# A change to a kernel

A Trainium2 kernel in raw Bass. Each change is traced through the code before it is run; then its result is given, and at the end why.

## The inputs

From the reference program:

~~~python
D_MODEL = 1024
BATCH = 1
SEQ = 512
DEPTH = 1
CHUNK = 64
QBLK = 128
MEM_LEN = 256
EPS = 1e-6
POOL_WIDTH = D_MODEL // 4
POOL_GROUPS = 4
POOL_GDIM = POOL_WIDTH // POOL_GROUPS
POOL_WINDOWS = (2, 4, 8, 16)
RWKV_WIDTH = D_MODEL // 4
RWKV_HEAD = 64
RWKV_HEADS = RWKV_WIDTH // RWKV_HEAD
D_DECAY_LORA = 64
D_AAA_LORA = 64
D_GATE_LORA = 128
RWKV_COLS = 3 * RWKV_WIDTH + D_DECAY_LORA + D_AAA_LORA + D_GATE_LORA
RWKV_SPLITS = tuple(int(i) for i in np.cumsum(
    [RWKV_WIDTH, RWKV_WIDTH, RWKV_WIDTH, D_DECAY_LORA, D_AAA_LORA]))
RWKV_GN_EPS = 64e-5
DIFF_WIDTH = D_MODEL // 2
DIFF_HEADS = 4
DIFF_VDIM = DIFF_WIDTH // DIFF_HEADS
DIFF_QK = DIFF_VDIM // 2
DIFF_COLS = 3 * DIFF_WIDTH
P_IN = POOL_WIDTH + RWKV_COLS + DIFF_COLS
XA_HEADS = 4
XA_HEAD = D_MODEL // XA_HEADS
D_FF = 2816
CONV_W = 3
F32 = jnp.float32
SGU_CHUNK = 128
SGU_GROUPS = 4
SGU_GROUP_DIM = 128
SGU_WIDTH = SGU_GROUPS * SGU_GROUP_DIM
N_HEADS = 8
HEAD_DIM = 64
IDX_HEADS = 8
IDX_DIM = 64
def setup_inputs(seed=0):
    out = dict(first_inputs(seed))
    for name, value in second_inputs(seed + 1).items():
        if name != "x":
            out[name + "_2"] = value
    for name, value in third_inputs(seed + 2).items():
        if name != "x":
            out[name + "_3"] = value
    return out
def setup_inputs(seed=0):
    import zlib
    import numpy as np
    out = dict(_drawn_inputs(seed))
    spreads = {}
    factors = {'xa_norm_g': 4.752, 'mem_norm_g': 3.297, 'xa_q_norm': 3.771, 'xa_k_norm': 4.059}
    for name, (base, spread) in spreads.items():
        noise = np.random.default_rng([zlib.crc32(name.encode()), seed]).standard_normal(out[name].shape)
        drawn = base * np.exp(spread * noise) if base else spread * noise
        out[name] = __import__('jax').numpy.asarray(drawn.astype(out[name].dtype))
    for name, factor in factors.items():
        out[name] = (out[name] * factor).astype(out[name].dtype)
    return out
~~~

## The kernel

This version passes the check below. Parts that the changes do not touch are left out, as marked.

~~~python
from contextlib import ExitStack, contextmanager
import math
import numpy as np
import concourse.bass as bass
from concourse import mybir
F32 = mybir.dt.float32
F32R = mybir.dt.float32r
ALU = mybir.AluOpType
ACT = mybir.ActivationFunctionType
AX = mybir.AxisListType.X
P = 128
D = 1024
KT = D // P
S = 512
# ... lines 15 to 22 left out
HD = 64
# ... lines 24 to 135 left out
        at = slice(j * D // of, (j + 1) * D // of)
        ins = self.nc.scalar.activation(self.hi[:, n % PARTS, at], self.ring[:, n % SLOTS, at], ACT.Copy)
# ... lines 138 to 143 left out
        at = slice(j * D // of, (j + 1) * D // of)
        ins = eng.tensor_tensor(self.lo[:, n % PARTS, at], self.ring[:, n % SLOTS, at], self.hi[:, n % PARTS, at].bitcast(F32), ALU.subtract)
# ... lines 146 to 169 left out
    def __init__(self, K, ctx, steps, rows, shape, norm=None, parts=ROW_PARTS, at=None, split=0):
        self.parts, self.split = parts, split
        self.norm, self.tiles = norm, shape[0] if len(shape) > 1 else 1
        self.nc, self.slabs, self.rows, self.steps, self.n0 = K.nc, K.slabs, rows, steps, K.slabs.n
# ... lines 174 to 232 left out
    nc.tensor.matmul(to, lhsT[0], rhs[0], start=start, stop=False)
    nc.tensor.matmul(to, lhsT[0], rhs[1], start=False, stop=False)
    return nc.tensor.matmul(to, lhsT[1], rhs[0], start=False, stop=stop)
def exact_hi(nc, to, lhsT, rhs, start):
    nc.tensor.matmul(to, lhsT[0], rhs[0], start=start, stop=False)
    nc.tensor.matmul(to, lhsT[1], rhs[0], start=False, stop=False)
def warm(K, bank, count, cols=512):
# ... lines 240 to 248 left out
class Core:
# ... lines 250 to 257 left out
        self.xn = ctx.enter_context(nc.sbuf_tensor("xn", [P, KT, T3], F32))
# ... lines 259 to 285 left out
    def pick(self, h, n, rows=8):
        return self.ident[0:rows, h:h + 1].to_broadcast((rows, n))
    def buf(self, ctx, name, shape, dtype=F32):
        self.count += 1
        return ctx.enter_context(self.nc.sbuf_tensor(f"{name}_{self.count}", shape, dtype))
    def next_at(self):
        return -(-self.nc.sbuf_base // WORD) * WORD
    def over(self, name, shape, at):
        return self.nc.alloc_sbuf_tensor_at(name, shape, F32R, offset=at)
# ... lines 295 to 299 left out
        both = ctx.enter_context(self.nc.sbuf_tensor(f"{name}_{self.count}", [P, skipped // 4 + 2 * words], F32R))
# ... lines 301 to 305 left out
    rows = space[:, 0:math.prod(shape[:-1]) * pitch].rearrange("p (r n) -> p r n", n=pitch)[:, :, 0:shape[-1]]
# ... lines 307 to 311 left out
    arrived, set_up = K.sem("inputs_arrived"), K.sem("eps_set")
# ... lines 313 to 334 left out
    def __init__(self, K, ctx, src, dst, gain, cols, arrived=None):
        self.arrived = arrived
        self.K, self.src, self.dst, self.gain, (self.lo, self.hi) = K, src, dst, gain, cols
# ... lines 338 to 341 left out
        self.squared, self.added, self.summed, self.rooted, self.inverted, self.spread, self.normed = (
            K.sem(n) for n in ("squared", "added", "summed", "rooted", "inverted", "spread", "normed"))
# ... lines 344 to 346 left out
        K, nc = self.K, self.K.nc
# ... lines 348 to 352 left out
        for rows, a, b in self.lots:
            nc.scalar.activation(self.rstd[0:rows, a:b], K.ps[0:rows, 3 + a:3 + b, 0], ACT.Sqrt, bias=K.eps_col[0:rows, :], scale=1.0 / D).then_inc(self.rooted, 1)
    def tensor(self, pe):
        K, nc = self.K, self.K.nc
# ... lines 357 to 366 left out
        K, nc = self.K, self.K.nc
# ... lines 368 to 383 left out
def norm_stage(K, src, dst, gain, cols, transfers=None):
# ... lines 385 to 402 left out
def residual_norm(K, ctx, gain, cols, arrived=None):
# ... lines 404 to 407 left out
        self.before = filled_before
# ... lines 409 to 415 left out
    def products(self, pe, product, drained=None):
# ... lines 417 to 450 left out
        to, lhsT, rhs = K.ps[:, b, 0:cols], cut(feed.slab(i), b * P, (b + 1) * P), feed.acts(i)
# ... lines 452 to 458 left out
    def __init__(self, K, ctx, gain, n, scale=None, known=False, arrived=None, src=None, like=None, apart=False, at=OPERAND_AT):
        self.K, self.n, self.arrived, self.bias = K, n, arrived, K.eps_col
        self.src = src or (lambda k: K.h[:, k, 0:n])
# ... lines 462 to 468 left out
        self.scale = scale if scale is not None else K.buf(ctx, "norm_scale", [P, n])[:]
# ... lines 470 to 478 left out
        K = self.K
        self.gain, self.split, self.known, self.before = gain, split, known, None
        self.hi_ready, self.lo_ready = K.sem("normed_hi_ready"), K.sem("normed_lo_ready")
        self.squared, self.added, self.summed, self.rooted, self.inverted, self.spread, self.scaled = (
            K.sem(f"norm_{name}") for name in ("squared", "added", "summed", "rooted", "inverted", "spread", "scaled"))
    def come_from(self, before):
        self.split, self.before = True, before
# ... lines 486 to 495 left out
        self.K.nc.vector.scalar_tensor_tensor(out=self.lo[:, k], in0=self.shaped(self.src(k)), scalar=self.K.vec(self.gain, k),
                                              in1=self.hi[:, k].bitcast(F32), op0=ALU.mult, op1=ALU.subtract).then_inc(self.lo_ready, 1)
# ... lines 498 to 509 left out
        K = self.K
# ... lines 511 to 515 left out
        K = self.K
        act.wait_ge(self.summed, 1)
        for rows, a, b in self.lots:
# ... lines 519 to 521 left out
        for rows, a, b in self.lots:
            self.K.nc.vector.reciprocal(self.rstd[0:rows, a:b], self.rstd[0:rows, a:b]).then_inc(self.inverted, 1)
    def spreads(self, pe):
        K = self.K
# ... lines 526 to 531 left out
        K = self.K
# ... lines 533 to 544 left out
        self.K.nc.vector.scalar_tensor_tensor(out=self.lo[:, k, META:T3], in0=self.h[:, k, 0:S], scalar=self.gains.both[:, k:k + 1],
                                              in1=self.hi[:, k, META:T3].bitcast(F32), op0=ALU.mult, op1=ALU.subtract).then_inc(self.lo_ready, 1)
# ... lines 547 to 572 left out
        self.K, self.ins, self.meta = K, ins, K.xn[:, :, 0:META]
        self.both, self.weight = (K.buf(ctx, f"carried_{n}", [P, KT]) for n in ("gains", "weight"))
# ... lines 575 to 577 left out
        K, nc = self.K, self.K.nc
        last = K.vec_all("norm_f_g_2")
# ... lines 580 to 588 left out
        self.K, self.h, self.to, self.rows, self.factor = K, K.h, K.xn, rows, factor
        self.total = rows.total[:, META:T3]
        self.rstd = K.buf(ctx, "last_rstd", [P, 4])
        self.scale = factor[:, META:T3]
        self.squared, self.added, self.summed, self.rooted, self.inverted, self.spread, self.kept, self.gained, self.normed = (
            K.sem(f"last_{n}") for n in ("squared", "added", "summed", "rooted", "inverted", "spread", "kept", "gained", "normed"))
# ... lines 595 to 639 left out
    def __init__(self, K, rows, name, tiles, banks, behind=0, early=False, first=0):
        self.K, self.nc, self.slabs, self.rows, self.tiles, self.count = K, K.nc, K.slabs, rows, tiles, tiles + behind
# ... lines 642 to 648 left out
        self.drained = K.sem(f"{name}_drained")
# ... lines 650 to 661 left out
    def product(self, pe, i, at=None, beside=None):
        slabs, rows, n = self.slabs, self.rows, self.n0 + i
        at = self.tile(i) if at is None else at
# ... lines 665 to 687 left out
        n, last = self.n0 + i, KT // 2 - 1
# ... lines 689 to 701 left out
        rows, slabs = self.rows, self.slabs
# ... lines 703 to 723 left out
        rows, slabs = self.rows, self.slabs
# ... lines 725 to 744 left out
    def __init__(self, K, ctx, name, rows, ups, downs, parts=None):
# ... lines 746 to 758 left out
        slabs, rows, nc = self.slabs, self.rows, self.nc
# ... lines 760 to 804 left out
    def add_residual(self, dve, cols, then=None):
# ... lines 806 to 831 left out
        self.K, self.then = K, then
# ... lines 833 to 843 left out
        feed, then = self.feed, self.then
# ... lines 845 to 855 left out
        K, feed, then = self.K, self.feed, self.then
# ... lines 857 to 866 left out
        self.K, self.minus_lambda, self.ins = K, minus_lambda, ins
# ... lines 868 to 1245 left out
def rwkv_chunk_stage(K, V, tok, out, ins):
# ... lines 1247 to 1251 left out
    PAIRS, LOTS = 2, 4
    with ExitStack() as local:
        masks_in = K.buf(local, "rwkv_masks", [P, 3 * CH + 2])
        spare = K.xn[:].rearrange("p k t -> p (k t)")
# ... lines 1256 to 1264 left out
        arrived, zeroed, b_zeroed, a_zeroed, unit_set, chain, a_ready, b_ready, r_ready, placed, ak_masked, rb_masked, w_filled, w_out, zh_filled, turned_h, zh_out, invh_out, dh_filled, low_out, low_ready, x_filled = (K.sem(f"rwkv_{n}") for n in (
# ... lines 1266 to 1268 left out
        z_filled, z_out, turned, inv_out, d_filled, d_added = ([K.sem(f"rwkv_{n}_{lot}") for lot in range(LOTS)] for n in (
# ... lines 1270 to 1523 left out
def rwkv_scan_stage(K, V, tok, mats, y, memory):
# ... lines 1525 to 1529 left out
    with ExitStack() as local:
# ... lines 1531 to 1535 left out
        u_filled, u_ready, s_filled, s_ready, y_filled, y_out, chain, cleared = (K.sem(n) for n in (
# ... lines 1537 to 1690 left out
def head_norm_stage(K, groups, beside, jobs, tile_rows, tile_count):
# ... lines 1692 to 1699 left out
    def shares(n):
        full, rest, heads = tokens[n] // P, tokens[n] % P, groups[n][1]
        return [(P, 0, full * heads)] * (full > 0) + [(rest, full * heads, (full + 1) * heads)] * (rest > 0)
    with ExitStack() as local:
# ... lines 1704 to 1716 left out
        turned, even_out, odd_out = K.sem("tok_turned"), K.sem("tok_even_out"), K.sem("tok_odd_out")
# ... lines 1718 to 1723 left out
        def take(e, n):
            src, place, t0, k = lots[n]
            e.wait_ge(turned, n + 1)
# ... lines 1727 to 1734 left out
        with K.stage() as block:
            @block.tensor
            def _(pe):
                def turn(n):
# ... lines 1739 to 1743 left out
                    last.then_inc(turned, 1)
                def sums(n):
                    tiles, heads, _, _ = groups[n]
# ... lines 1747 to 1757 left out
                def spreads(n):
                    heads = groups[n][1]
# ... lines 1760 to 1839 left out
def attention_stage(K, units, rows, scores, value, place, bias=None, diagonal=None, parts=1, ramp=False, minus_lambda=None, width=HD, value_rows=None, first=None, late=None, woven=None, paired=False, depth=2):
# ... lines 1841 to 1855 left out
    with ExitStack() as local:
# ... lines 1857 to 1862 left out
        padded, spread, scored, maxed, exped, inverted, p_ready, turned, pT_out, o_filled, o_out, chain = (K.sem(n) for n in (
# ... lines 1864 to 1874 left out
        with K.stage() as block:
# ... lines 1876 to 1879 left out
            def _(pe):
                def score(u):
                    keys = units[u][2] * rows
# ... lines 1883 to 1891 left out
                def transposes(u):
# ... lines 1893 to 1903 left out
                    last.then_inc(turned, 1)
# ... lines 1905 to 1934 left out
            def _(dve):
                link = Chain(dve, chain)
                def maxima(u):
                    keys = units[u][2] * rows
# ... lines 1939 to 1960 left out
                def joins(u):
                    keys = units[u][2] * rows
                    dve.wait_ge(inverted, parts * (u + 1))
                    pp = p[0:rows, u % KEEP]
                    nc.vector.scalar_tensor_tensor(out=pp[:, 0, 0:keys], in0=pp[:, 1, 0:keys], scalar=stat[0:rows, u % KEEP, 1, 3:4],
                                                   in1=pp[:, 0, 0:keys], op0=ALU.mult, op1=ALU.add).then_inc(p_ready, 1)
# ... lines 1967 to 1980 left out
            def _(act):
                def exps(u):
                    keys = units[u][2] * rows
                    if u >= KEEP:
                        act.wait_ge(turned, u - KEEP + 1)
# ... lines 1986 to 1990 left out
                def turned_out(u):
                    kt = units[u][2]
                    act.wait_ge(turned, u + 1)
# ... lines 1994 to 2020 left out
            def _(pool):
# ... lines 2022 to 2025 left out
                for u in range(U):
                    keys = units[u][2] * rows
# ... lines 2028 to 2030 left out
                    if parts == 1:
                        nc.gpsimd.tensor_scalar(pp[:, 0, 0:keys], pp[:, 0, 0:keys], inv, None, ALU.mult).then_inc(p_ready, 1)
                    else:
                        nc.gpsimd.tensor_scalar(factors[0:rows, u % KEEP, :], K.ident[0:rows, 0:rows], inv, None, ALU.mult).then_inc(spread, 1)
def mixer_1(K, y, ins):
    nc = K.nc
    with ExitStack() as mix:
        z = K.buf(mix, "rwkv_z", [P, 8, 1 + S])
        with ExitStack() as rec:
# ... lines 2040 to 2043 left out
            with ExitStack() as early:
# ... lines 2045 to 2051 left out
                with ExitStack() as att:
# ... lines 2053 to 2057 left out
                    def scores(unit, part, lo, hi, to):
# ... lines 2059 to 2071 left out
            spare = z[:].rearrange("p k t -> p (k t)")
# ... lines 2073 to 2204 left out
def cross_attention(K, rows, o, k, v, ins):
    nc = K.nc
    with ExitStack() as xa:
# ... lines 2208 to 2210 left out
        def scores(unit, part, lo, hi, to):
# ... lines 2212 to 2219 left out
def conv_ffn_1(K, rows, y, then):
    nc = K.nc
    with ExitStack() as local:
# ... lines 2223 to 2229 left out
        conv, gelu, chain, multiplied = (K.sem(n) for n in ("conv_done", "gelu_done", "conv_chain", "ffn_multiplied"))
# ... lines 2231 to 2308 left out
class Sgu:
    def __init__(self, K, ctx, u, vg, b, tables, ins):
        self.K, self.u, self.vg, self.b, self.ins = K, u, vg, b, ins
# ... lines 2312 to 2319 left out
    def take_moments(self, dve, link, c):
        nc, stats, moments = self.K.nc, self.stats, self.moments
        link(nc.vector.bn_stats(stats[:, c, :], self.vg[:, c, :]))
# ... lines 2323 to 2334 left out
    def centre(self, dve, c):
        nc, vg = self.K.nc, self.vg
        nc.vector.tensor_scalar(vg[:, c, :], vg[:, c, :], self.moments[:, c, 0:1], self.stats[:, c, 2:3], ALU.subtract, ALU.mult).then_inc(self.centred, 1)
    def gain(self, pool, c):
        nc, vg = self.K.nc, self.vg
        pool.wait_ge(self.centred, c + 1)
# ... lines 2341 to 2351 stand in the diff
    for n in range(3 * heads):
        lanes[LOGITS + n // 2].append(("logit", n))
    for n, i in enumerate(ROT):
        lanes[i].append(("rot", n))
    lanes[ROT[0]].append(("weights", 0))
    for g in range(4):
        lanes[19 + (g + 1) // 2].append(("mix", g))
    line = [lane for group in lanes for lane in group]
    place = {lane: n for n, lane in enumerate(line)}
    table, part, relu = spare[:, 0:2, :], spare[:, 2:4, :], spare[:, 4:6, :]
    wide_w = spare[:, 6, :]
    with ExitStack() as local:
# ... lines 2364 to 2372 stand in the diff
        def lane_bank(lane):
            return K.ps[:, 6 + place[lane] % 2, :]
        def free(e, lane):
            if place[lane] < 2:
                e.wait_ge(rows.scaled, 1)
                return
# ... lines 2379 to 2385 stand in the diff
            @block.sync
            def _(sp):
                sp.dma_start(table[:, 0, :], ins["c_cos"]).then_inc(arrived, 16)
                sp.dma_start(table[:, 1, :], ins["c_sin"]).then_inc(arrived, 16)
                sp.dma_start(causal[:], ins["c_causal"]).then_inc(arrived, 16)
                sgu.load(sp)
                cols.sync(sp)
            @block.tensor
            def _(pe):
                def lane_work(lane):
# ... lines 2396 to 2398 left out
                    if kind == "rot":
                        x, size = roped_tiles[n]
                        pe.wait_ge(arrived, 48)
                        pe.wait_ge(drained, 1 + n)
                        nc.tensor.matmul(to[0:size], K.rot[0:size, 0:size], x, start=True, stop=True).then_inc(turned, 1)
                    elif kind == "weights":
                        pe.wait_ge(weights_in, 1)
                        for i in range(4):
# ... lines 2407 to 2416 stand in the diff
                            last = nc.tensor.matmul(to[:, c * P:(c + 1) * P], vg[:, c, n * P:(n + 1) * P], sgu.w[:, n, :], start=True, stop=True)
                        last.then_inc(mix_filled, 1)
                for i in range(SLABS):
                    def beside(kt, i=i):
                        at = {1: 0, 3: 1, 5: 2, 7: 3}.get(kt, 9)
# ... lines 2422 to 2432 left out
                    if VG <= j < KK:
                        pe.wait_ge(taken, j - VG + 1)
# ... lines 2435 to 2438 left out
            def _(act):
                def take(to, j, filled, first, func):
# ... lines 2441 to 2444 left out
                    nc.scalar.activation(to[:, j - first, :], K.ps[:, bank(j), :], func, scale=rows.rstd[:, j - first:j - first + 1]).then_inc(taken, 1)
                cols.start_hi(act)
                for i in range(SLABS):
                    for kind, n in lanes[i]:
                        if kind == "weights":
                            act.wait_ge(weights_turned, 1)
                            nc.scalar.activation(wi[:].rearrange("p i h -> p (i h)"), lane_bank((kind, n))[:, 0:32], ACT.Copy,
                                                 scale=float(64.0 ** -0.5 * 8.0 ** -0.5)).then_inc(weights_out, 1)
                        if kind == "logit":
                            act.wait_ge(logit_filled, n + 1)
                            if n >= 2:
                                act.wait_ge(summed, n - 1)
                            nc.scalar.activation(relu[:, n % 2, 0:keys(n)], lane_bank((kind, n))[:, 0:keys(n)], ACT.Relu).then_inc(relued, 1)
# ... lines 2458 to 2471 stand in the diff
                    if UU < i <= UU + 4:
                        t = i - UU - 1
                        act.wait_ge(drained, UU - 4 + t + 1)
                        nc.scalar.activation(u[:, t, :], u[:, t, :], ACT.Gelu_apprx_tanh).then_inc(gelu_done, 1)
# ... lines 2476 to 2478 left out
            def _(dve):
                link = Chain(dve, chain)
                def rope(n):
                    x, size = roped_tiles[n]
                    dve.wait_ge(cos_done, n + 1)
                    dve.wait_ge(rot_out, n + 1)
                    nc.vector.tensor_tensor(x, x, part[0:size, n % 2, :], ALU.add).then_inc(roped, 1)
                cols.start_lo(dve)
                dve.wait_ge(arrived, 48)
                for i in range(SLABS):
                    for kind, n in lanes[i]:
                        src = lane_bank((kind, n))
                        if kind == "rot":
                            size = roped_tiles[n][1]
                            dve.wait_ge(turned, n + 1)
                            if n >= 2:
# ... lines 2495 to 2508 stand in the diff
                                dve.wait_ge(summed, n + 1)
                                link(nc.vector.tensor_tensor(sc[:, row * P:], sc[:, row * P:], causal[:], ALU.add))
                        elif kind == "mix":
                            dve.wait_ge(mix_filled, n + 1)
                            dve.wait_ge(roped, len(roped_tiles))
                            if n >= 2:
                                dve.wait_ge(multiplied, n - 1)
                            nc.vector.tensor_tensor(part[:, n % 2, :], src, sgu.b[:, n, :], ALU.add).then_inc(mix_out, 1)
                    if not (VG <= i < KK or i >= VV):
                        cols.done(dve, i)
# ... lines 2519 to 2525 stand in the diff
                            to = qi[:, i - QI, :] if i < VG else k[:, i - KK, :] if i < QQ else u[:, i - UU, :]
                            nc.vector.tensor_tensor(to, src, rows.scale, ALU.mult).then_inc(drained, 1)
                    cols.ahead_lo(dve, i)
                    for kind, n in lanes[i]:
                        if kind == "rot":
                            rope(n)
                    if 9 <= i < 13:
                        dve.wait_ge(taken, i - 8)
                        sgu.take_moments(dve, link, i - 9)
                    if i == 13:
                        sgu.invert(dve, link)
                    if 14 <= i < 18:
# ... lines 2538 to 2563 stand in the diff
                    nc.gpsimd.tensor_tensor(u[:, g, :], u[:, g, :], part[:, g % 2, :], ALU.mult).then_inc(multiplied, 1)
LATE_GATES = 2
def gates_select_stage(K, rows, gate, scores, mask, spare, ins):
    nc = K.nc
    TILES, ROUNDS, SHORT = 16, TOPK // 8, 6
    above, equal, work = spare[:, 0, :], spare[:, 1, :], spare[:, 2, :]
    with ExitStack() as local:
# ... lines 2571 to 2574 left out
        one = spare[:, 3, :]
        drained = cols.drained
        arrived, chain = K.sem("causal_arrived"), K.sem("select_chain")
        with K.stage() as block:
# ... lines 2579 to 2602 left out
            def _(dve):
                link = Chain(dve, chain)
                def choose(i, n):
                    sc, wk = scores[i][:], work[:, 0:(i + 1) * P]
# ... lines 2607 to 2609 left out
                def keep(i):
                    keys = (i + 1) * P
                    sc, wk, last = scores[i][:], work[:, 0:keys], top[:, 7:8]
                    link(nc.vector.tensor_scalar(above[:, 0:keys], sc, last, 0.0, ALU.is_gt, ALU.add, accum_out=count[:, 0:1]))
                    link(nc.vector.tensor_scalar(equal[:, 0:keys], sc, last, None, ALU.is_equal))
                    link(nc.vector.tensor_scalar(count[:, 1:2], count[:, 0:1], -1.0, float(TOPK), ALU.mult, ALU.add))
                    link(nc.vector.tensor_tensor_scan(wk, one[:, 0:keys], equal[:, 0:keys], 0.0, ALU.mult, ALU.add))
                    link(nc.vector.scalar_tensor_tensor(out=wk, in0=wk, scalar=count[:, 1:2], in1=equal[:, 0:keys], op0=ALU.is_le, op1=ALU.mult))
                    link(nc.vector.tensor_tensor(wk, wk, above[:, 0:keys], ALU.add))
                    link(nc.vector.tensor_scalar(mask[:, i, 0:keys], wk, -NEG, NEG, ALU.mult, ALU.add))
# ... lines 2620 to 2631 left out
class WovenMerge:
# ... lines 2633 to 2676 left out
    def vector(self, dve, n):
        if n < self.KS:
            dve.wait_ge(self.hi_ready, n + 1)
            self.K.nc.vector.tensor_tensor(self.lo[:, n], self.x[:, n, :], self.hi[:, n].bitcast(F32), ALU.subtract).then_inc(self.lo_ready, 1)
# ... lines 2681 to 2729 left out
class Network2:
    TILES = FF2 // P
    def __init__(self, K, ctx, gains):
# ... lines 2733 to 2735 left out
        self.out = Residual(K, lambda j: K.xn[:, j, 0:S], KT, rows, parts)
# ... lines 2737 to 2780 left out
def block_2_mixer(K, rows, y, ins):
    with ExitStack() as mix:
        yb, u = y[:, 0:4, :], y[:, 4:8, :]
        q, v, k, k_odd, qi = (K.buf(mix, n, [P, 4, S]) for n in ("dsa_q", "dsa_v", "dsa_k", "dsa_k_odd", "index_q"))
        wi = K.buf(mix, "index_weights", [P, 4, 8])
        more = K.buf(mix, "branch_gates", [P, 4, S])
# ... lines 2787 to 2800 stand in the diff
                h, i, _ = unit
                return K.nc.tensor.matmul(to, q[:, h // 2, i * P:(i + 1) * P], (k, k_odd)[h % 2][:, h // 2, lo:hi], start=True, stop=True)
            attention_stage(K, [(h, i, i + 1) for h in range(8) for i in range(4)], P, part_scores,
                            lambda h, t, d: v[:, t, h * HD:(h + 1) * HD],
                            lambda unit, d: yb[:, unit[0] // 2, unit[1] * P:(unit[1] + 1) * P],
                            bias=lambda unit: mask[:, unit[1], 0:unit[2] * P], paired=True, depth=3,
                            woven=WovenMerge(K, rows, u, gate, lambda m: K.xn[:, m, 0:S]))
        merge_stage(K, yb, gate, lambda m: K.xn[:, m, 0:S])
# ... lines 2809 to 2840 left out
class Rates:
    def __init__(self, K, ctx, heads, x, e, keep):
        self.K, self.heads, self.x, self.e, self.keep = K, heads, x, e, keep
# ... lines 2844 to 2846 left out
    def exponents(self, dve, link):
        K, nc, x, e, heads = self.K, self.K.nc, self.x, self.e, self.heads
        link(nc.vector.tensor_scalar(x[:, 0, :], heads[:, 0, :], K.vec("fgt_bias_3")[0:8, :], None, ALU.add))
        link(nc.vector.tensor_scalar(x[:, 1, :], heads[:, 2, :], K.vec("gdn_dt_bias_3")[0:8, :], None, ALU.add))
        link(nc.vector.tensor_scalar(e, x, -1.0, None, ALU.mult))
        nc.vector.tensor_tensor(e, e, x, ALU.min).then_inc(self.e_ready, 1)
    def sums(self, dve, link):
        nc, x, e, heads = self.K.nc, self.x, self.e, self.heads
# ... lines 2855 to 2858 left out
        nc.vector.tensor_tensor_scan(heads[:, 0, :], heads[:, 3, :], x[:, 0, :], 0.0, ALU.mult, ALU.add).then_inc(self.f_summed, 1)
# ... lines 2860 to 2863 left out
        nc.vector.tensor_tensor_scan(heads[:, 2, :], self.keep, x[:, 1, :], 0.0, ALU.mult, ALU.add).then_inc(self.summed, 1)
# ... lines 2865 to 2871 left out
    def decays(self, act):
        nc, heads = self.K.nc, self.heads
# ... lines 2874 to 2876 left out
def mix_in_3_stage(K, network, fq, fk, fv, gin, wide_heads, causal, scale, factor, ins):
# ... lines 2878 to 2880 left out
    (arrived, padded, ones_set, conv, done, chain, raw_ready, squared, summed, rooted, inverted, normed, turned, turned_out, q_drained, q_scaled, rows_arrived, zeroed) = (K.sem(n) for n in (
        "tables_arrived", "fox_padded", "fox_zeroed", "gdn_conv_done", "gdn_silu_done", "mix3_chain", "heads_raw", "gdn_squared", "gdn_summed",
        "gdn_rooted", "gdn_inverted", "gdn_normed", "fv_turned", "fv_out", "fox_q_drained", "fox_q_scaled", "fox_rows_arrived", "fox_k_zeroed"))
    with ExitStack() as local:
# ... lines 2885 to 2891 left out
        heads = wide_heads[0:8]
# ... lines 2893 to 2899 left out
        with K.stage() as block:
            @block.sync
            def _(sp):
# ... lines 2903 to 2910 left out
                for h in range(FOX_HEADS):
                    row = (1 - h % 2) * HD
                    sp.dma_start(fk[row:row + 1, h, :], heads[h:h + 1, 0, :]).then_inc(rows_arrived, 16)
# ... lines 2914 to 2917 left out
            def _(pe):
# ... lines 2919 to 2926 left out
                def turns(f):
# ... lines 2928 to 2934 left out
                    last.then_inc(turned, 1)
# ... lines 2936 to 2955 left out
            def _(act):
# ... lines 2957 to 2972 left out
                for i in range(TILES):
# ... lines 2974 to 2987 left out
                    if i == 3:
                        act.wait_ge(drained, 1)
                        act.wait_ge(cleared, 1)
                        for n in range(3):
                            nc.scalar.activation(heads[:, n, :], raw[32 * n:32 * n + 8], ACT.Copy).then_inc(raw_ready, 1)
# ... lines 2993 to 2996 left out
                    if TURN <= i < TURN + 4:
                        f = i - TURN
                        act.wait_ge(turned, f + 1)
# ... lines 3000 to 3012 left out
            def _(dve):
# ... lines 3014 to 3018 left out
                for i in range(TILES):
# ... lines 3020 to 3038 left out
                    elif i < FQ:
# ... lines 3040 to 3042 left out
                        if f >= 2:
                            dve.wait_ge(turned, f - 1)
# ... lines 3045 to 3065 left out
            def _(pool):
# ... lines 3067 to 3077 left out
                for o in range(2):
                    other = halves(1 - o)
                    nc.gpsimd.memset(fq[other, o:FOX_HEADS:2, :], 0.0).then_inc(ones_set, 1)
# ... lines 3081 to 3096 left out
def gate_3_stage(K, rows, yf, yg, gates, merge_rows):
# ... lines 3098 to 3104 left out
    with ExitStack() as local:
# ... lines 3106 to 3113 left out
        with K.stage() as block:
# ... lines 3115 to 3179 left out
            def _(pool):
# ... lines 3181 to 3183 left out
                for t in range(4):
# ... lines 3185 to 3187 left out
                    if t < 2:
                        pool.wait_ge(pre_hi, t + 1)
                        nc.gpsimd.tensor_tensor(merge_rows[1][:, t], tail_pair(yf, t), merge_rows[0][:, t].bitcast(F32), ALU.subtract).then_inc(pre_lo, 1)
def gdn_rates_stage(K, wide_heads, q, q0, tok, last_decay, k_wide, zeroed, keys, values, rooms, ins):
    nc = K.nc
    heads = wide_heads[0:8]
# ... lines 3194 to 3197 left out
    with ExitStack() as local:
        turned, turned_out, spread, chain, q_filled, q_out, last_in, picked, cleared, tiles_turned, tiles_out = (K.sem(n) for n in (
# ... lines 3200 to 3207 left out
        with K.stage() as block:
# ... lines 3209 to 3213 left out
            def _(pe):
# ... lines 3215 to 3224 left out
                last.then_inc(turned, 1)
# ... lines 3226 to 3242 left out
            def _(dve):
                link = Chain(dve, chain)
                nc.vector.tensor_copy(last_sum[:], wide_heads[:, 2, :].rearrange("h (c i) -> h c i", i=C3)[:, :, C3 - 1]).then_inc(last_in, 1)
                dve.wait_ge(turned, 1)
# ... lines 3247 to 3251 left out
                nc.vector.tensor_tensor(tok[:, 3], sums, tok[:, 1], ALU.subtract).then_inc(turned_out, 1)
# ... lines 3253 to 3303 left out
LOTS = 2 * NC3
UNITS, GROUPS, SPREAD = QUAD * LOTS, 3, 3
# ... lines 3306 to 3321 left out
def gdn_chunk_stage(K, gin, wide_heads, tok, k_tok, v_tok, out, rooms, state):
# ... lines 3323 to 3330 left out
    with ExitStack() as local:
        chain = K.sem("gdn_chain")
# ... lines 3333 to 3336 left out
        masked, turned, inv_out, z_filled, z_out, d_filled, d_added, x_filled, x_out = ([K.sem(f"gdn_{n}_{r}") for r in range(SPREAD)] for n in (
            "masked", "turned", "inv_out", "z_filled", "z_out", "d_filled", "d_added", "x_filled", "x_out"))
        rhs_ready = K.sem("gdn_rhs_ready")
        def over(x, n, width):
            c, q = divmod(n, 2)
            return tok[:, x, c, q:GDN_HEADS:2].unsqueeze(2).to_broadcast((C3, QUAD, width))
        def own(t, n):
            c, q = divmod(n, 2)
            return t[0:C3, c, q:GDN_HEADS:2, :]
# ... lines 3346 to 3381 left out
        with K.stage() as block:
            @block.tensor
            def _(pe):
# ... lines 3385 to 3408 left out
                def step(n, l, second):
# ... lines 3410 to 3429 left out
                    last.then_inc(turned[r], 1)
# ... lines 3431 to 3452 left out
                for g in range(GROUPS):
# ... lines 3454 to 3458 left out
                    last.then_inc(taken, 1)
# ... lines 3460 to 3469 left out
            def _(dve):
                link = Chain(dve, chain)
                def weigh(n):
# ... lines 3473 to 3477 left out
                    nc.vector.tensor_tensor(own(attnT, n), queries_bank(n), own(attnT, n), ALU.mult).then_inc(attn_ready, 1)
                nc.vector.memset(lower[:], 0.0).then_inc(lower_cleared, 1)
                def subtract(n):
                    dve.wait_ge(sums_filled, n + 1)
                    nc.vector.tensor_tensor(own(attnT, n), sums_bank(n), over(1, n, C3), ALU.subtract).then_inc(subtracted, 1)
# ... lines 3483 to 3491 left out
                for g in range(GROUPS):
                    dve.wait_ge(taken, g + 1)
# ... lines 3494 to 3529 left out
            def _(act):
                for n in range(LOTS):
                    act.wait_ge(subtracted, n + 1)
                    nc.scalar.activation(own(attnT, n), own(attnT, n), ACT.Abs).then_inc(absolute, 1)
# ... lines 3534 to 3564 left out
            def _(pool):
# ... lines 3566 to 3579 left out
                for n in range(LOTS):
                    if n >= 2:
                        pool.wait_ge(x_filled[(n - 2) % SPREAD], 2 * ((n - 2) // SPREAD) + 2)
                    keys, values = (own(t.rearrange("p c (h i) -> p c h i", i=HD), n) for t in (k_tok, v_tok[:]))
# ... lines 3584 to 3591 left out
def gdn_scan_stage(K, mats, k_tail, q0, last_decay, y, gate_rows, state, rooms):
# ... lines 3593 to 3595 left out
    with ExitStack() as local:
# ... lines 3597 to 3600 left out
        v_filled, v_ready, s_filled, s_ready, y_filled, y_out, chain = (K.sem(n) for n in (
# ... lines 3602 to 3662 left out
def merge_3_stage(K, yf, yg, gates, merge_rows, merged):
    nc = K.nc
    filled, drained, gated = K.sem("merge3_filled"), K.sem("merge3_drained"), K.sem("merge3_gated")
    with ExitStack() as local:
# ... lines 3667 to 3673 left out
        def taken(e, g, b):
# ... lines 3675 to 3823 left out
def conv_ffn_3(K, rows, out):
    nc = K.nc
    with ExitStack() as local:
# ... lines 3827 to 3833 left out
        conv, silu, chain, multiplied = (K.sem(n) for n in ("conv3_done", "silu_done", "conv3_chain", "ffn3_multiplied"))
# ... lines 3835 to 3890 left out
def block_3(K, ins, out):
    with ExitStack() as mix:
# ... lines 3893 to 3905 left out
        with ExitStack() as fox:
# ... lines 3907 to 3912 left out
            def scores(unit, part, lo, hi, to):
# ... lines 3914 to 4038 left out
~~~

## The check

Each version is built for the chip and then run in the instruction-level simulator with its race detector on. The run must end, and the outputs must be finite and agree with the reference within bounds. A version can fail by a data race, a semaphore race, a deadlock, NaN or inf, wrong values, a read of memory that it has not written, or a refusal by the build. The simulator fills memory that was never written with NaN and refuses most reads of bytes that still belong to an earlier tile. The race detector takes semaphore waits and drains, with what follows from them, as order. Queue order serves between TensorE's matmuls and transposes, except in the row-tile case below; on another engine it does not order a compute instruction's write after an earlier compute instruction's read, whatever the distance. It also counts as data races, when nothing orders them, two engines on one PSUM bank and 32-partition quadrant, reads included; two matmuls from different row tiles of one tiling mode into one bank and quadrant; and two Pool instructions in which different Q7 cores both read or both write the same 16 partitions, the cores being counted from each operand's start partition. A wait on an engine's compute instruction covers its earlier compute instructions. Most reads of SBUF or PSUM bytes last written under another tensor's name are refused, padding included.

## Change 1, to the kernel above

~~~diff
--- before.py
+++ after.py
@@ -2341,11 +2341,12 @@
         nc.gpsimd.tensor_tensor(vg[:, c, :], vg[:, c, :], self.ln[:, 0, :], ALU.mult).then_inc(self.scaled, 1)
         pool.wait_ge(self.scaled, c + 1)
         nc.gpsimd.tensor_tensor(vg[:, c, :], vg[:, c, :], self.ln[:, 1, :], ALU.add).then_inc(self.normed, 1)
-def front_2_stage(K, sgu, rows, u, vg, q, v, k, k_odd, qi, ki, wi, scores, spare, ins):
+def front_2_stage(K, sgu, rows, u, vg, q, v, k, k_odd, qi, ki, stacked, wi, scores, spare, ins):
     nc = K.nc
     IDX, QI, VG, KK, QQ, UU, VV, SLABS = 0, 1, 5, 9, 13, 17, 21, 25
     LOGITS, heads = 11, 8
-    roped_tiles = [(ki[0:HD, 0, :], HD)] + [(x[:, t, :], P) for x in (qi, k, q) for t in range(4)]
+    ki_raw = spare[0:HD, 7, :]
+    roped_tiles = [(ki_raw, HD)] + [(x[:, t, :], P) for x in (qi, k, q) for t in range(4)]
     KEYS = 5
     ROT = [6, 7, 8, 9, 10, 11, 12, 13, 14, 15, 16, 17, 18]
     lanes = [[] for _ in range(SLABS)]
@@ -2364,9 +2365,9 @@
         cols = Columns(K, rows, "front2", SLABS, 6)
         causal = K.buf(local, "causal", [P, P])
         drained = cols.drained
-        (arrived, turned, rot_out, cos_done, roped, chain, weights_in, weights_turned, weights_out, key_twice, keys_cleared, keys_parted, logit_filled, relued, summed, gelu_done, taken,
+        (arrived, turned, rot_out, cos_done, roped, chain, weights_in, weights_turned, weights_out, key_hi, key_lo, stack_hi, stack_lo, keys_cleared, keys_parted, logit_filled, relued, summed, gelu_done, taken,
          mix_filled, mix_out, multiplied, vg_filled, v_filled) = (K.sem(n) for n in (
-            "front2_arrived", "rope_turned", "rope_part", "rope_cos", "roped", "front2_chain", "weights_in", "weights_turned", "weights_out", "key_twice", "keys_cleared", "keys_parted", "logits_filled", "relued",
+            "front2_arrived", "rope_turned", "rope_part", "rope_cos", "roped", "front2_chain", "weights_in", "weights_turned", "weights_out", "index_key_hi", "index_key_lo", "index_stack_hi", "index_stack_lo", "keys_cleared", "keys_parted", "logits_filled", "relued",
             "logits_summed", "gelu_done", "token_major_out", "sgu_filled", "sgu_added", "sgu_done", "vg_filled", "dsa_v_filled"))
         def bank(j):
             return j % 6
@@ -2379,7 +2380,13 @@
             kind, n = line[place[lane] - 2]
             e.wait_ge({"rot": rot_out, "weights": weights_out, "logit": relued, "mix": mix_out}[kind], n + 1)
         def keys(n):
-            return (2 + n // heads) * P
+            return (2 + n % 3) * P
+        def own(h):
+            return slice(h % 2 * HD, h % 2 * HD + HD)
+        def other(h):
+            return slice((1 - h % 2) * HD, (1 - h % 2) * HD + HD)
+        def stacks_at(i):
+            return [h for h in range(heads) if 9 + 3 * h // 2 == i]
         def feature_turn(j):
             return j if j < VG else j - 4
         with K.stage() as block:
@@ -2407,10 +2414,12 @@
                             last = nc.tensor.transpose(to[:, i * 8:(i + 1) * 8], wide_w[HD:HD + 8, i * P:(i + 1) * P], K.ident[HD:HD + 8, HD:HD + 8])
                         last.then_inc(weights_turned, 1)
                     elif kind == "logit":
-                        i, h = 1 + n // heads, n % heads
-                        pe.wait_ge(roped, 5)
-                        pe.wait_ge(key_twice, 1)
-                        nc.tensor.matmul(to[:, 0:keys(n)], qi[:, h // 2, i * P:(i + 1) * P], ki[:, h % 2, 0:keys(n)], start=True, stop=True).then_inc(logit_filled, 1)
+                        h, i = n // 3, 1 + n % 3
+                        pe.wait_ge(stack_lo, h + 1)
+                        pe.wait_ge(key_lo, 2)
+                        for part_of in range(2):
+                            last = nc.tensor.matmul(to[:, 0:keys(n)], stacked[:, h % 4, i * P:(i + 1) * P], ki[:, part_of, 0:keys(n)], start=part_of == 0, stop=part_of == 1)
+                        last.then_inc(logit_filled, 1)
                     else:
                         pe.wait_ge(sgu.normed, 4)
                         for c in range(4):
@@ -2458,14 +2467,20 @@
                     cols.ahead_hi(act, i)
                     if i == 7:
                         act.wait_ge(roped, 1)
-                        act.wait_ge(keys_cleared, 2)
-                        nc.scalar.activation(ki[HD:P, 1, :], ki[0:HD, 0, :], ACT.Copy).then_inc(key_twice, 1)
+                        for o in range(2):
+                            nc.scalar.activation(ki[o * HD:(o + 1) * HD, 0, :], ki_raw, ACT.Copy).then_inc(key_hi, 1)
+                    for h in stacks_at(i):
+                        act.wait_ge(roped, 2 + h // 2)
+                        if h >= 4:
+                            act.wait_ge(logit_filled, 3 * (h - 3))
+                        nc.scalar.activation(stacked[own(h), h % 4, P:S], qi[own(h), h // 2, P:S], ACT.Copy).then_inc(stack_hi, 1)
                     if i == KK - 1:
                         for j in range(VG, KK):
                             take(vg, j, vg_filled, VG, ACT.Gelu_apprx_tanh)
                     if 0 <= i - ROT[KEYS] - 1 < 4:
                         t = i - ROT[KEYS] - 1
                         act.wait_ge(roped, KEYS + t + 1)
+                        act.wait_ge(keys_cleared, 1)
                         nc.scalar.activation(k_odd[HD:P, t, :], k[HD:P, t, :], ACT.Copy).then_inc(keys_parted, 1)
                     if i == 13:
                         sgu.root(act)
@@ -2495,14 +2510,14 @@
                                 dve.wait_ge(roped, n - 1)
                             nc.vector.tensor_tensor(part[0:size, n % 2, :], src[0:size], table[0:size, 1, :], ALU.mult).then_inc(rot_out, 1)
                         elif kind == "logit":
-                            row, h = 1 + n // heads, n % heads
+                            h, row = n // 3, 1 + n % 3
                             sc = scores[row][:]
                             dve.wait_ge(relued, n + 1)
                             dve.wait_ge(weights_out, 1)
                             if h == 0:
                                 ins_ = nc.vector.tensor_scalar(sc, relu[:, n % 2, 0:keys(n)], wi[:, row, 0:1], None, ALU.mult)
                             else:
-                                dve.wait_ge(summed, n)
+                                dve.wait_ge(summed, n - 2)
                                 ins_ = nc.vector.scalar_tensor_tensor(out=sc, in0=relu[:, n % 2, 0:keys(n)], scalar=wi[:, row, h:h + 1], in1=sc, op0=ALU.mult, op1=ALU.add)
                             ins_.then_inc(summed, 1)
                             if h == heads - 1:
@@ -2519,7 +2534,7 @@
                         src = K.ps[:, bank(i), :]
                         if i == IDX:
                             nc.vector.tensor_tensor(wide_w[HD:HD + 8], src[HD:HD + 8], rows.scale[HD:HD + 8], ALU.mult).then_inc(weights_in, 1)
-                            nc.vector.tensor_tensor(ki[0:HD, 0, :], src[0:HD], rows.scale[0:HD], ALU.mult).then_inc(drained, 1)
+                            nc.vector.tensor_tensor(ki_raw, src[0:HD], rows.scale[0:HD], ALU.mult).then_inc(drained, 1)
                         elif QQ <= i < UU:
                             nc.vector.scalar_tensor_tensor(out=q[:, i - QQ, :], in0=src, scalar=HD ** -0.5, in1=rows.scale, op0=ALU.mult, op1=ALU.mult).then_inc(drained, 1)
                         else:
@@ -2538,26 +2553,39 @@
                         sgu.centre(dve, i - 14)
             @block.gpsimd
             def _(pool):
-                nc.gpsimd.memset(ki[HD:P, 0, :], 0.0).then_inc(keys_cleared, 1)
-                pool.wait_ge(keys_cleared, 1)
-                nc.gpsimd.memset(ki[0:HD, 1, :], 0.0).then_inc(keys_cleared, 1)
-                pool.wait_ge(keys_cleared, 2)
+                def stack_low(h):
+                    pool.wait_ge(stack_hi, h + 1)
+                    nc.gpsimd.tensor_tensor(stacked[other(h), h % 4, P:S], qi[own(h), h // 2, P:S], stacked[own(h), h % 4, P:S].bitcast(F32), ALU.subtract).then_inc(stack_lo, 1)
                 rows.add(pool)
                 pool.wait_ge(rows.added, KT - 1)
                 nc.gpsimd.memset(k_odd[0:HD], 0.0).then_inc(keys_cleared, 1)
-                pool.wait_ge(keys_cleared, 3)
+                pool.wait_ge(keys_cleared, 1)
                 pool.wait_ge(arrived, 48)
                 for n, (x, size) in enumerate(roped_tiles):
                     pool.wait_ge(turned, n + 1)
                     if n:
                         pool.wait_ge(cos_done, n)
                     nc.gpsimd.tensor_tensor(x, x, table[0:size, 0, :], ALU.mult).then_inc(cos_done, 1)
+                    if n == 2:
+                        pool.wait_ge(key_hi, 2)
+                        pool.wait_ge(cos_done, n + 1)
+                        for o in range(2):
+                            if o:
+                                pool.wait_ge(key_lo, 1)
+                            nc.gpsimd.tensor_tensor(ki[o * HD:(o + 1) * HD, 1, :], ki_raw, ki[0:HD, 0, :].bitcast(F32), ALU.subtract).then_inc(key_lo, 1)
+                        pool.wait_ge(key_lo, 2)
+                    for h in stacks_at(ROT[n]):
+                        pool.wait_ge(cos_done, n + 1)
+                        stack_low(h)
+                        pool.wait_ge(stack_lo, h + 1)
                     if n >= len(roped_tiles) - 4:
                         sgu.gain(pool, n - len(roped_tiles) + 4)
                 pool.wait_ge(sgu.normed, 4)
+                stack_low(heads - 1)
+                pool.wait_ge(stack_lo, heads)
                 pool.wait_ge(keys_parted, 4)
                 nc.gpsimd.memset(k[HD:P], 0.0).then_inc(keys_cleared, 1)
-                pool.wait_ge(keys_cleared, 4)
+                pool.wait_ge(keys_cleared, 2)
                 for g in range(4):
                     pool.wait_ge(mix_out, g + 1)
                     pool.wait_ge(gelu_done, g + 1)
@@ -2787,14 +2815,16 @@
         def gate(m):
             return K.xn[:, m, 0:S] if m < KT else (qi, more)[m // 4 - 2][:, m % 4, :]
         with ExitStack() as att:
+            mask_at = K.next_at()
             mask = K.buf(att, "dsa_mask", [P, 4, S])
             with ExitStack() as front:
                 vg = K.buf(front, "sgu_v", [P, 4, S])
-                ki = K.buf(front, "index_k", [P, 2, S])
+                ki = K.buf(front, "index_k", [P, 2, S], F32R)
+                stacked = K.over("index_q_stacked", [P, 4, S], mask_at)
                 scores = {i: K.buf(front, "index_score", [P, (i + 1) * P]) for i in range(1, 4)}
                 with ExitStack() as gating:
                     sgu = Sgu(K, gating, u, vg, yb, more, ins)
-                    front_2_stage(K, sgu, rows, u, vg, q, v, k, k_odd, qi, ki, wi, scores, K.xn[:, :, 0:S], ins)
+                    front_2_stage(K, sgu, rows, u, vg, q, v, k, k_odd, qi, ki, stacked, wi, scores, K.xn[:, :, 0:S], ins)
                 rows.renew(split=True, known=True)
                 gates_select_stage(K, rows, gate, scores, mask, vg, ins)
             def part_scores(unit, part, lo, hi, to):
~~~

### Trace

1. The diff in order.
 - `front_2_stage` gains `stacked`. `ki_raw = spare[0:HD, 7, :]` replaces `ki[0:HD, 0, :]` as roped tile 0.
 - Semaphores: `key_twice` goes; `key_hi`, `key_lo`, `stack_hi`, `stack_lo` come.
 - `keys(n)` becomes `(2 + n % 3) * P`. `own`, `other`, `stacks_at` are new.
 - PE logit: head-major, two matmuls from `stacked` and `ki`.
 - ScalarE: two key copies at i == 7, stack copies at `stacks_at(i)`, a `keys_cleared` wait before `k_odd`.
 - VectorE: head-major sums with `summed, n - 2`; the drain goes to `ki_raw`.
 - Pool: two memsets go; `stack_low` and the key remainders come; the `keys_cleared` counts shift by 2.
 - Block: `ki` is F32R; `stacked` lies over the mask.

2. Semaphore tuple. There are 20 names up to `taken` and five after. The string list has 13 up to "index_stack_lo", "relued" is the 17th, "token_major_out" the 20th, then five. The pairing agrees.

3. Schedule numbers. `9 + 3 * h // 2` gives 9, 10, 12, 13, 15, 16, 18, 19 for h = 0..7. Pool meets them through `ROT[n]` = 6..18, so at n = 3, 4, 6, 7, 9, 10, 12; h = 7 is the explicit `stack_low(heads - 1)`. Every head occurs once on each engine, in rising order, so `stack_hi, h + 1` and `stack_lo, h + 1` count correctly. Logit n = 3h + (i-1) sits in slab 11 + n//2: h0 in 11-12, h4 in 17-18, h7 in 21-22.

4. Can key parts be read before they exist? The index slab drains into `ki_raw`, Pool multiplies it, VectorE ropes it and raises `roped` to 1. ScalarE waits `roped, 1` and writes `ki[0:64, 0]` and `ki[64:128, 0]`. Pool at n = 2 waits `key_hi, 2`, then writes both halves of `ki[:, 1]`. PE waits `key_lo, 2`. All of `ki` is written under its own name. `ki_raw` is slot 7 of `spare`; slots 0-1 hold the tables, 2-3 `part`, 4-5 `relu`, 6 `wide_w`, so the printed lines give slot 7 no other user here.

5. Are the removed zeros needed? Formerly a zero half chose the head's partitions. Now head h has its high part in `own(h)` and its remainder in `other(h)`, while both halves of `ki` repeat the key. The two accumulating matmuls give (hi+lo)·khi + (hi+lo)·klo, the full product. No zero half is required. `stacked` is written only in `P:S` and read for i = 1..3, columns 128..511, so every read column was written.

6. Does slot reuse, `h % 4`, race? For h = 4 ScalarE waits `logit_filled, 3`, which means n = 0, 1, 2 of head 0 are complete. For h = 7 it waits 12, the end of head 3. Pool's earlier read of the same high half led to `stack_lo`, then the logits, then this wait. Pool's new low write follows `stack_hi`, hence the same wait. Closed.

7. Pool core ownership. The Trainium skill's GPSIMD page says consecutive Pool instructions are no barrier between the cores. `stack_low(1)` reads partitions 64-127 with cores 0-3, while the full-height multiply uses cores 4-7 there. Before it stands `pool.wait_ge(cos_done, n + 1)` and after it `pool.wait_ge(stack_lo, h + 1)`. The key remainders have `cos_done, n + 1` before, `key_lo, 1` between and `key_lo, 2` after. The last call follows `sgu.normed, 4` and is followed by `stack_lo, heads`. The `k[HD:P]` memset is followed by `keys_cleared, 2`. All crossings are fenced.

8. `keys_cleared`. Increments are now two: `k_odd` first, `k` second. The second comes after `keys_parted, 4`, whose copies come after ScalarE's wait for 1. The waits for 1 and 2 are each met by one increment only.

9. VectorE sums. Row r is written at n = r-1, r+2, and so on. For n = 3 the wait is `summed, 1`, met by n = 0, the previous write of that row. For n = 23 it is 21, met by n = 20. All increments come from VectorE. The causal add waits `n + 1`. `keys(n)` gives 256, 384, 512, the widths of score rows 1, 2, 3, and `row*P:` is the last 128 columns. ScalarE's `summed, n - 1` still frees the `relu` slot of n-2.

10. Can the new cross-waits lock up?
 - Slab 11: logit 0 needs `stack_lo` 1; Pool n = 3 needs turn 4 (slab 9) and ScalarE's step 9, which needs `roped, 2` from slab 7.
 - Step 13: VectorE's `rope(7)` precedes `invert`, needing multiply 8. Pool's n = 6 stack before that needs ScalarE's step 12, where the stack copy stands before the `k_odd` copy. ScalarE's `root` at 13 comes after its own stack copy.
 - Step 15: head 4 needs logits of slabs 11-12. Logit 12 in slab 17 needs Pool n = 9, slab 15.
 - Slab 19: the mix needs `sgu.normed` 4, hence Pool n = 12 and head 6's copy at ScalarE 18, which needs nine logits, done by slab 15. Head 7 needs ScalarE 19 and twelve logits, done by slab 16; its first logit is in slab 21.
 - VectorE's mix 2 at slab 20 waits `multiplied, 1`, reached after Pool passes head 7, which needs only ScalarE 19.
 
 Every edge points to an earlier slab or an earlier place in the same slab.

11. Operands. Matmul operands are both F32R, written by ScalarE and Pool into F32R tiles; the kernel's `merge_rows` subtraction on Pool already writes that way. `stack_low`'s inputs both start at `own(h)`; only the output is at the other half. The check counts Pool cores from each operand's start. ACT writes `ki[64:128]` from partitions 0-63, as the old `key_twice` copy did. PSUM banks 6 and 7 are still released through `relued`.

12. Memory under `stacked`. It needs 8 KiB per partition, the size of `mask`. `mask_at = K.next_at()` rounds the base up to WORD; if `mask` started below that, the tail of slot 3 would reach into `vg`. The constant and the base are in left-out lines. The mask is first written in the next stage, and `mask[:, i, 0:keys]` is rewritten there for the tiles of `keep`; tile 0's writer is left out, but it had to exist already for the mask to be finite.

13. Weighing. Key parts, stack reuse, Pool cores, counts and slab order all close. The riskiest access is ScalarE's overwrite of `stacked[own(h), h % 4]`, closed by `act.wait_ge(logit_filled, 3 * (h - 3))`. What stays open is the alignment of `mask_at` in unseen lines. The forecast is a pass.

Verdict before the run: it passes the check (chance of passing: 77 in 100).

### Result

The version passed the check. It also gave the right result on a Trainium2 chip.

## Why change 1 passed

A near version failed with a data race:

~~~text
RaceCondition: Serialization hazard (Pool instruction with Q7 core 4 writing SBUF partitions 64-79 then Pool instruction with Q7 core 0 writing SBUF partitions 64-79): the earlier instruction is Pool instruction #159 and engine Pool is only synchronized with Pool instructions through #158 when the current instruction issues; two Q7 cores both reading, or both writing, the same 16 SBUF partitions at the same time can corrupt data and hang the Pool engine (seen on trn2 hardware). Make the Pool engine wait for the earlier instruction's completion before it issues the current one.
Earlier instruction:
[cut]
~~~

From that version to this one:

~~~diff
--- before.py
+++ after.py
@@ -2569,11 +2569,19 @@
                     if n == 2:
                         pool.wait_ge(key_hi, 2)
+                        pool.wait_ge(cos_done, n + 1)
                         for o in range(2):
+                            if o:
+                                pool.wait_ge(key_lo, 1)
                             nc.gpsimd.tensor_tensor(ki[o * HD:(o + 1) * HD, 1, :], ki_raw, ki[0:HD, 0, :].bitcast(F32), ALU.subtract).then_inc(key_lo, 1)
+                        pool.wait_ge(key_lo, 2)
                     for h in stacks_at(ROT[n]):
+                        pool.wait_ge(cos_done, n + 1)
                         stack_low(h)
+                        pool.wait_ge(stack_lo, h + 1)
                     if n >= len(roped_tiles) - 4:
                         sgu.gain(pool, n - len(roped_tiles) + 4)
                 pool.wait_ge(sgu.normed, 4)
+                stack_low(heads - 1)
+                pool.wait_ge(stack_lo, heads)
                 pool.wait_ge(keys_parted, 4)
                 nc.gpsimd.memset(k[HD:P], 0.0).then_inc(keys_cleared, 1)
~~~

The fragile place is the Pool stream. Every full-height multiply such as `nc.gpsimd.tensor_tensor(x, x, table[0:size, 0, :], ALU.mult)` starts at partition 0, so core 4 writes partitions 64-79. The second key remainder, `ki[o * HD:(o + 1) * HD, 1, :]` with o = 1, starts at partition 64, so core 0 writes 64-79. `stack_low` with `other(h)` at 64 does the same.

The deciding rule is in the check and the message: cores count from the operand's start, and two must not write the same 16 partitions unordered. The Trainium skill's GPSIMD page adds that consecutive Pool instructions are no barrier.

The near version lacked the fences. The message does not name the lines. Likely #159 is the n = 2 multiply: its own `pool.wait_ge(cos_done, n)` covers the n = 1 multiply, which fits "through #158", and the later one is the o = 1 remainder. `key_hi` there depends on `roped, 1`, not on the n = 2 multiply. In this version `pool.wait_ge(cos_done, n + 1)` orders that pair; `key_lo, 2` and `stack_lo, h + 1` guard the next full-height multiply.

By its printed diff the near version also lacked `stack_low(heads - 1)`, so `pe.wait_ge(stack_lo, h + 1)` at h = 7 could not have been met; not run, as the race came first.

The trace in hindsight. The forecast was right. Step 7 decided it: it lists the full-height multiply's cores 4-7 against cores 0-3 and names the `cos_done`, `key_lo` and `stack_lo` waits that the near version lacked.

Step 10 is false in "which needs only ScalarE 19": before head 7's call Pool also waits `sgu.normed, 4`, and before `multiplied` it waits `keys_parted, 4`, `mix_out, 1` and `gelu_done, 1`. These come earlier too, so the conclusion stands.

Step 12 rested on left-out lines for the WORD alignment and a guess about tile 0's mask writer; the pass settles both for this build. The other recounted numbers hold.

To carry over. When half-height Pool instructions that write at partition 64 are put among full-height ones starting at partition 0, check for a completion wait on each side, since core 0 and core 4 then serve the same partitions.
